# A change to a kernel

A Trainium2 kernel in Tile. Each change is traced through the code before it is run; then its result is given, and at the end why.

## The inputs

From the reference program:

~~~python
D_MODEL = 1024
BATCH = 1
SEQ = 256
DEPTH = 2
D_MIX = D_MODEL
HEAD_DIM = 64
A_HEADS = 6
A_DIM = A_HEADS * HEAD_DIM
IDX_HEADS = 4
IDX_DIM = 64
TOPK_MAX = 256
Q_BLOCK = 128
B_HEADS = 6
B_DK = 64
B_DV = 64
B_DIM = B_HEADS * B_DV
HGRN_CHUNK = 64
C_GROUPS = 4
C_DIM = D_MIX - A_DIM - B_DIM
C_GROUP_DIM = C_DIM // C_GROUPS
C_CHUNK = 128
ROPE_THETA = 10000.0
F_DENSE = 2816
N_EXPERTS = 8
TOP_K = 2
F_EXPERT = 3584
N_DENSE = (DEPTH + 1) // 2
N_MOE = DEPTH // 2
EPS = 1e-6
IN_WIDTHS = (A_DIM, HEAD_DIM, HEAD_DIM, IDX_HEADS * IDX_DIM, IDX_DIM, IDX_HEADS, B_HEADS * B_DK, B_HEADS * B_DK, B_HEADS * B_DV, B_HEADS * B_DV, 2 * C_DIM)
IN_DIM = sum(IN_WIDTHS)
kernel_name = "hybrid_dsa_hgrn2_gmlp_moe_block"
_drawn_inputs = setup_inputs
def setup_inputs(seed: int = 0) -> dict:
    key = jax.random.key(seed)
    ks = jax.random.split(key, 24)
    nrm = lambda k, shape, s: jax.random.normal(k, shape, jnp.float32) * s
    x = nrm(ks[0], (BATCH, SEQ, D_MODEL), 1.0)
    c = nrm(ks[1], (BATCH, D_MODEL), 1.0)
    offsets = jax.random.randint(ks[2], (BATCH, 1), 0, 4096, dtype=jnp.int32)
    positions = offsets + jnp.arange(SEQ, dtype=jnp.int32)[None, :]
    return {
        "x": x,
        "c": c,
        "positions": positions,
        "w_ada": nrm(ks[3], (DEPTH, D_MODEL, 6 * D_MODEL), 0.5 * D_MODEL ** -0.5),
        "b_ada": nrm(ks[4], (DEPTH, 6 * D_MODEL), 0.02),
        "g_norm_mix": 1.0 + nrm(ks[5], (DEPTH, D_MODEL), 0.02),
        "g_norm_ffn": 1.0 + nrm(ks[6], (DEPTH, D_MODEL), 0.02),
        "w_in": nrm(ks[7], (DEPTH, D_MODEL, IN_DIM), D_MODEL ** -0.5),
        "w_out": nrm(ks[8], (DEPTH, D_MIX, D_MODEL), D_MIX ** -0.5),
        "hgrn_lb_logits": nrm(ks[9], (DEPTH, B_HEADS * B_DK), 0.5),
        "hgrn_out_norm": 1.0 + nrm(ks[10], (DEPTH, B_DV), 0.02),
        "gmlp_vnorm_g": 1.0 + nrm(ks[11], (DEPTH, C_DIM), 0.02),
        "gmlp_vnorm_b": nrm(ks[12], (DEPTH, C_DIM), 0.02),
        "gmlp_w_s": nrm(ks[13], (DEPTH, C_GROUPS, C_CHUNK, C_CHUNK), C_CHUNK ** -0.5),
        "gmlp_b_s": 1.0 + nrm(ks[14], (DEPTH, C_GROUPS, C_CHUNK), 0.02),
        "ffn_w_gate": nrm(ks[15], (N_DENSE, D_MODEL, F_DENSE), D_MODEL ** -0.5),
        "ffn_w_up": nrm(ks[16], (N_DENSE, D_MODEL, F_DENSE), D_MODEL ** -0.5),
        "ffn_w_down": nrm(ks[17], (N_DENSE, F_DENSE, D_MODEL), F_DENSE ** -0.5),
        "moe_w_router": nrm(ks[18], (N_MOE, D_MODEL, N_EXPERTS), D_MODEL ** -0.5),
        "moe_w_gate": nrm(ks[19], (N_MOE, N_EXPERTS, D_MODEL, F_EXPERT), D_MODEL ** -0.5),
        "moe_w_up": nrm(ks[20], (N_MOE, N_EXPERTS, D_MODEL, F_EXPERT), D_MODEL ** -0.5),
        "moe_w_down": nrm(ks[21], (N_MOE, N_EXPERTS, F_EXPERT, D_MODEL), F_EXPERT ** -0.5),
        "g_final": 1.0 + nrm(ks[22], (D_MODEL,), 0.02),
    }
def setup_inputs(seed=0):
    import zlib
    import numpy as np
    out = dict(_drawn_inputs(seed))
    spreads = {}
    factors = {'g_norm_mix': 3.318,
     'g_norm_ffn': 3.084,
     'hgrn_out_norm': 7.275,
     'gmlp_vnorm_g': 8.0,
     'gmlp_vnorm_b': 23.982,
     'gmlp_b_s': 8.0,
     'g_final': 8.046}
    for name, (base, spread) in spreads.items():
        noise = np.random.default_rng([zlib.crc32(name.encode()), seed]).standard_normal(out[name].shape)
        drawn = base * np.exp(spread * noise) if base else spread * noise
        out[name] = __import__('jax').numpy.asarray(drawn.astype(out[name].dtype))
    for name, factor in factors.items():
        out[name] = (out[name] * factor).astype(out[name].dtype)
    return out
~~~

## The kernel

This version passes the check below. Parts that the changes do not touch are left out, as marked.

~~~python
import math
from contextlib import ExitStack
import concourse.bass as bass
import concourse.tile as tile
from concourse import mybir
from concourse._compat import with_exitstack
F32 = mybir.dt.float32
F32R = mybir.dt.float32r
BF16 = mybir.dt.bfloat16
I32 = mybir.dt.int32
U32 = mybir.dt.uint32
AF = mybir.ActivationFunctionType
OP = mybir.AluOpType
AX = mybir.AxisListType
PSUM = bass.MemoryType.PSUM
P = 128
S = 256
D = 1024
KC = D // P
NL = 2
F_DENSE = 2816
F_EXP = 3584
NE = 8
# ... lines 24 to 29 left out
GROUPS = "bf bg bq iq tb aq cu cv".split()
C_ID, C_TRI, C_ONE, C_IOTA = (P * i for i in range(4))
C_MEAN = 4 * P
C_I8 = C_MEAN + 1
C_HALF = C_I8 + NE
C_FRQ = C_HALF + 1
C_SGN = C_FRQ + 1
C_W = C_SGN + 1
F_SW32, F_SW64, F_INV, F_TRIL = (P * i for i in range(4))
F_RST = 4 * P
F_BLK = F_RST + S
F_W = F_BLK + 2
NEG = -1.0e30
ORDER = ["bf bg bq iq ada ada tb ada aq cu cv ada", "bf iq bq tb aq cu bg cv"]
# ... lines 44 to 51 stand in the diff
TWO_PI_A = 6.28125
TWO_PI_B = 0.0019350051879882812
TWO_PI_C = 2.0 * math.pi - TWO_PI_A - TWO_PI_B
@with_exitstack
def trunk(ctx: ExitStack, tc: tile.TileContext, I, out):
    nc = tc.nc
    V, A, G, T = nc.vector, nc.scalar, nc.gpsimd, nc.tensor
    base = ctx.enter_context(tc.tile_pool(name="base", bufs=1))
# ... lines 60 to 67 stand in the diff
    ps = ctx.enter_context(tc.tile_pool(name="ps", bufs=1, space=PSUM))
    def ph(name, w=512):
        return ps.tile([P, 512], F32, tag="ph", name=name, bufs=2)[:, :w]
    def pt(name, w=512):
        return ps.tile([P, 512], F32, tag="pt", name=name, bufs=2)[:, :w]
    def pb(name, w=512):
        return ps.tile([P, 512], F32, tag="pb", name=name, bufs=3)[:, :w]
    def pc(name, w=512):
        return ps.tile([P, 512], F32, tag="pc", name=name, bufs=1)[:, :w]
    late1 = hold.tile([P, 4096], F32, tag="late1", name="late1")
    late2 = hold.tile([P, 4096], F32, tag="late2", name="late2")
    def three(t, i, n=3):
        return t[:, i * S:(i + n) * S].rearrange("p (a s) -> p a s", a=n)
    qz_ = late1[:, :6 * S].rearrange("p (a e s) -> p a e s", a=3, e=2)
    hx_ = [three(late1, 6), three(late1, 9)]
    hb_ = three(late1, 12)
    cos_ = late1[:, 15 * S:]
    R_ = three(late2, 0, 6)
    lg_ = three(late2, 6, 6)
    vb_ = late2[:, 12 * S:15 * S].rearrange("p (t c) -> p t c", t=2)
    kB_ = late2[:, 15 * S:]
    def load_raw(src, name, cuts=1):
        n = 1
        for s in src.shape[1:]:
            n *= s
        t = rawp.tile([P, 4096], F32, tag="raw", name=name)
        v = t[:, :n]
        if len(src.shape) == 3:
            src = src.rearrange("p k n -> p (k n)")
        n //= cuts
        for i in range(cuts):
            nc.sync.dma_start(v[:, i * n:(i + 1) * n], src[:, i * n:(i + 1) * n])
        return v
    def late(ins):
        tc.keep_in_program_order(ins)
    def split(v, name, pin=False):
        n = v.shape[1]
        hi = wp.tile([P, 1024], F32R, tag="whi", name="h_" + name)[:, :n]
        lo = wp.tile([P, 1024], F32R, tag="wlo", name="l_" + name)[:, :n]
        A.copy(hi, v)
        x = V.tensor_tensor(lo, v, hi.bitcast(F32), op=OP.subtract)
        if pin:
            late(x)
        return hi, lo
    def mm3(o, a, b, first, last):
        T.matmul(o, a[0], b[0], start=first, stop=False)
        T.matmul(o, a[1], b[0], start=False, stop=False)
        T.matmul(o, a[0], b[1], start=False, stop=last)
    condb = fbase.tile([P, D], F32, name="condb")
    nc.sync.dma_start(condb, I["c"].to_broadcast([P, D]))
    bada = fbase.tile([P, NL, 48], F32, name="bada")
    A.dma_start(bada, I["b_ada"])
    gn = base.tile([P, 2 * NL + 1, KC], F32, name="gn")
    A.dma_start(gn, I["gn"])
    cst = base.tile([P, C_W], F32, name="cst")
    G.dma_start(cst, I["cst"])
    csf = fbase.tile([P, F_W], F32, name="csf")
    xT = base.tile([P, KC, S], F32, name="xT")
    A.dma_start(xT, I["xT"])
    posi = fp.tile([P, S], I32, tag="rz", name="posi", bufs=2)
    G.dma_start(posi, I["pos"].to_broadcast([P, S]))
    lbl = fbase.tile([P, NL, 3], F32, name="lbl")
    G.dma_start(lbl, I["lbl"])
    lmask = fbase.tile([P, len(FINE), 64], I32, name="lmask")
    gv = fbase.tile([P, NL, 2, 2], F32, name="gv")
    onorm = fbase.tile([P, NL], F32, name="onorm")
    wr = fbase.tile([P, KC, NE], F32, name="wr")
# ... lines 135 to 143 stand in the diff
    A.activation(condb, condb, AF.Silu)
    mods = [[(base if l else fbase).tile([P, KC], F32, name=f"mod{l}_{i}") for i in range(6)] for l in range(NL)]
    def ada(l, j):
        w = load_raw(I["w_ada"][l, j], f"ada{l}_{j}", 4 if l == 0 and j < 4 else 1)
        i, c = j // 2, 4 * (j % 2)
        m = mods[l][i]
        for q in range(4):
            sc = w[:, q * D:(q + 1) * D]
            V.tensor_tensor_reduce(sc, sc, condb, scale=1.0, scalar=0.0,
                                   op0=OP.mult, op1=OP.add, accum_out=m[:, c + q:c + q + 1])
        V.tensor_tensor(m[:, c:c + 4], m[:, c:c + 4], bada[:, l, 4 * j:4 * j + 4], op=OP.add)
    def ada_steps(l, j):
        w = load_raw(I["w_ada"][l, j], f"ada{l}_{j}")
# ... lines 157 to 159 left out
        for q in range(4):
            sc = w[:, q * D:(q + 1) * D]
            x = V.tensor_tensor_reduce(sc, sc, condb, scale=1.0, scalar=0.0,
                                       op0=OP.mult, op1=OP.add, accum_out=m[:, c + q:c + q + 1])
            late(x)
            if q < 3:
                yield
        V.tensor_tensor(m[:, c:c + 4], m[:, c:c + 4], bada[:, l, 4 * j:4 * j + 4], op=OP.add)
    def mod(l, i):
        return mods[l][i]
    class Norm:
        def __init__(self, name, bank=pc, tmp=None, direct=False):
            self.name, self.n, self.bank, self.route, self.direct = name, 0, bank, None, direct
            self.tmp = tmp or (lambda k: sml.tile([P, S], F32, tag="sq", name=f"sq{name}{k}", bufs=2))
        def mean(self, v, first, last):
            for t in range(2):
                T.matmul(self.acc[:, t:t + 1], v[:, t * P:(t + 1) * P], cst[:, C_MEAN:C_MEAN + 1],
                         start=first and t == 0, stop=last, skip_group_check=True)
        def square(self, k):
            first, last = self.n == 0, self.n == KC - 1
            if first:
                self.acc = self.bank("ms" + self.name)
            if first and not self.direct:
                s_ = self.sum = sml.tile([P, S], F32, tag="sqs", name="sqs" + self.name, bufs=1)
            else:
                s_ = self.tmp(k)
            A.activation(s_, xT[:, k], AF.Square)
            if self.direct:
                self.mean(s_, first, last)
            elif not first:
                V.tensor_tensor(self.sum, self.sum, s_, op=OP.add)
            if self.route is not None:
                for t in range(2):
                    T.matmul(self.acc[:, 8 + 8 * t:16 + 8 * t], xT[:, k, t * P:(t + 1) * P], self.route[:, k],
                             start=first and t == 0, stop=last, skip_group_check=True)
            if last and not self.direct:
                self.mean(self.sum, self.route is None, True)
            self.n += 1
        def rsqrt(self):
            return rsqrt(self.acc[:, 0:2], 2, self.name)
        def factor(self):
            y = self.rsqrt()
            rb = pb("rb" + self.name, S)
            for t in range(2):
                T.matmul(rb[:, t * P:(t + 1) * P], y[:, t:t + 1].to_broadcast([P, P]), ident, start=True, stop=True)
            return rb
    def norm_mod(norm, gain, sc, sh, name):
        rb = norm.factor()
        tc.no_sync_barrier()
        am = sml.tile([P, KC], F32, tag="am", name="am" + name)
        V.scalar_tensor_tensor(am, sc, 1.0, gain, op0=OP.add, op1=OP.mult)
        both = hold.tile([P, 2, KC, S], F32R, tag="hold", name="h" + name)
        hi, lo = both[:, 0], both[:, 1]
# ... lines 213 to 222 left out
        ang = sml.tile([P, S], F32, tag="sq", name="ang", bufs=2)
        n = sml.tile([P, S], F32, tag="sq", name="angn", bufs=2)
# ... lines 225 to 227 left out
        V.tensor_scalar(n, n, MAGIC, None, op0=OP.subtract)
# ... lines 229 to 233 left out
        A.activation(ct, ang, AF.Sin, scale=0.5)
        V.tensor_tensor(ct, ct, ct, op=OP.mult)
# ... lines 236 to 256 left out
    chosen, gated = set(), set()
    def tick(n=1):
        for _ in range(n):
# ... lines 260 to 267 left out
    early = {}
    def first_piece(w, ncol, name):
        early[name] = split(w[:, :D // ncol * ncol], f"{name}0")
    def pieces(w, ncol, name):
        kk = D // ncol
        for k in range(KC):
            if k % kk == 0:
                if k:
                    tick()
                piece = early.pop(name, None) or split(w[:, k * ncol:min(k + kk, KC) * ncol], f"{name}{k}")
            yield tuple(x[:, (k % kk) * ncol:(k % kk + 1) * ncol] for x in piece)
        tick()
    def proj_feat(w, h, ncol, name, put, late=False):
        bk = [pb(f"{name}p{c}") for c in range((ncol + S - 1) // S)]
        os = [bk[c // 2][:, (c % 2) * S:(c % 2) * S + S] for c in range(ncol // P)]
        rounds = (((0, 0), (1, 0)), ((0, 1),)) if late else (((0, 0), (1, 0), (0, 1)),)
        wks = pieces(w, ncol, name)
        for n, ij in enumerate(rounds):
# ... lines 286 to 290 left out
            for k, wk in enumerate(wks):
                for c, o in enumerate(os):
                    x, y = tuple(x[:, c * P:(c + 1) * P] for x in wk), (h[0][:, k], h[1][:, k])
                    for i, j in ij:
                        T.matmul(o, x[i], y[j], start=k + i + j + c % 2 == 0, stop=k == KC - 1 and j == 1,
                                 skip_group_check=True)
        for c, o in enumerate(os):
            put(c, o)
    def proj_tok(w, h, ncol, name, put):
        os = [pb(f"{name}p{t}", ncol) for t in range(2)]
# ... lines 301 to 327 left out
        for g2 in range(2):
# ... lines 329 to 340 left out
    def hgrn(l, qz, kkT, lf, at, vtok, sg, done):
# ... lines 342 to 357 left out
        V.tensor_tensor(bk, b, bk, op=OP.subtract)
# ... lines 359 to 422 left out
        for hp in range(3):
            o = bk[hp // 2][:, (hp % 2) * S:(hp % 2) * S + S]
            for e in range(2):
                rows = slice(64 * e, 64 * e + 64)
# ... lines 427 to 431 left out
            sq = sml.tile([P, S], F32, tag="sq", name=f"hsq{l}_{hp}", bufs=2)
# ... lines 433 to 438 left out
            rb = ph(f"hr{l}_{hp}", S)
# ... lines 440 to 446 left out
    def topk(l, R, kB, iws, bias):
        scores = {}
        for t in (1, 0):
# ... lines 450 to 452 left out
            for e in range(2):
                o = pt(f"ix{l}_{t}{e}").rearrange("p (a s) -> p a s", a=2)[:, :, :n]
                rows = slice(64 * e, 64 * e + 64)
# ... lines 456 to 459 left out
            sc = bias[t][:, :n]
# ... lines 461 to 475 left out
        def close(t):
            sc = scores[t]
# ... lines 478 to 488 left out
    def attend(l, t, R, kB, vtok, bias, oa):
# ... lines 490 to 499 left out
        sm = sml.tile([P, 6], F32, tag="sm", name=f"sm{l}_{t}")
        for e in range(2):
            hs = slice(3 * e, 3 * e + 3)
            rows = slice(64 * e, 64 * e + 64)
# ... lines 504 to 526 left out
        for e in range(2):
            rows = slice(64 * e, 64 * e + 64)
# ... lines 529 to 542 left out
    def mixers(l, h, adas, norm, nxt):
# ... lines 544 to 558 left out
        sg = fp.tile([P, 3, S], F32, tag="sg", name=f"sg{l}")
# ... lines 560 to 562 left out
        at = fp.tile([P, 2, 6, P], F32, tag="at", name=f"at{l}")
# ... lines 564 to 568 left out
        bias = [fp.tile([P, S], F32, tag="score", name=f"sc{l}_{t}", bufs=2) for t in range(2)]
# ... lines 570 to 596 left out
        def put_q(c, o):
            for e in range(2):
                rows = slice(64 * e, 64 * e + 64)
# ... lines 600 to 636 left out
        rest = [(j, ada_steps(l, j)) for j in adas]
# ... lines 638 to 642 left out
        def parts(ks, src, tags):
# ... lines 644 to 683 left out
    def accumulate(l, acc, mix, w, k):
# ... lines 685 to 689 left out
        for m in range(KC):
            o = acc[m % 4][:, (m // 4) * S:(m // 4) * S + S]
            sl = slice(m * P, m * P + P)
# ... lines 693 to 695 left out
    def add_gated(k, o, gate):
        V.scalar_tensor_tensor(xT[:, k], o, gate[:, k:k + 1], xT[:, k], op0=OP.mult, op1=OP.add)
# ... lines 698 to 702 left out
    def dense_ffn(h, gate, adas, norm, nxt):
        acc = [(ph, ph, pt, pt)[i](f"fa{i}") for i in range(4)]
        nf = F_DENSE // P
        def up(f):
# ... lines 707 to 728 left out
            ah = fp.tile([P, S], F32R, tag="score", name=f"fah{f}", bufs=2)
            al = sml.tile([P, S], F32R, tag="sq", name=f"fal{f}", bufs=2)
# ... lines 731 to 733 left out
        def down(f, w, ah, al):
            dn = split(w[:, 2 * D:3 * D], f"f{f}_2")
            for m in range(KC):
                o = acc[m % 4][:, (m // 4) * S:(m // 4) * S + S]
                sl = slice(m * P, m * P + P)
                first = f == 0 and m < 4
                T.matmul(o, dn[0][:, sl], ah, start=first, stop=False, skip_group_check=True)
                T.matmul(o, dn[1][:, sl], ah, start=False, stop=False, skip_group_check=True)
                T.matmul(o, dn[0][:, sl], al, start=False, stop=f == nf - 1, skip_group_check=True)
        prev = None
        na = len(adas)
        for f in range(nf):
# ... lines 746 to 748 left out
            prev = cur
# ... lines 750 to 752 left out
        down(nf - 1, *prev)
        for m in range(KC):
            add_gated(m, acc[m % 4][:, (m // 4) * S:(m // 4) * S + S], gate)
            norm.square(m)
    rt = {}
    def to_tokens(k):
        f, q = divmod(k, 4)
# ... lines 760 to 762 left out
        if q == 0:
            for t in range(2):
                rt["tok"][f, t] = ((ph, pt), (pt, pb))[f][t](f"ht{t}{f}")
        v = rt["v"][k // 6][:, k % 6]
        A.activation(v, xT[:, k], AF.Copy, scale=rt["am"][:, k:k + 1])
        for t in range(2):
            T.transpose(rt["tok"][f, t][:, q * P:(q + 1) * P], v[:, t * P:(t + 1) * P], ident)
    def warm(n, v):
        for _ in range(n):
            late(T.matmul(rt["idle"], ident, v, start=True, stop=True))
    def first_moe(norm):
        am = rt["am"] = base.tile([P, KC], F32, name="amr")
        V.scalar_tensor_tensor(am, mod(1, 4), 1.0, gn[:, 3], op0=OP.add, op1=OP.mult)
        o = pt("rsh", NE)
        v = fbase.tile([P, KC, NE], F32, name="rshk")
        V.tensor_tensor(v, wr, mod(1, 3).unsqueeze(2).to_broadcast([P, KC, NE]), op=OP.mult)
        u = fbase.tile([P, NE], F32, name="rshs")
        V.tensor_reduce(u, v.rearrange("p k e -> p e k"), axis=AX.X, op=OP.add)
        T.matmul(o, ones, u, start=True, stop=True)
        sh = rt["shift"] = base.tile([P, NE], F32, name="rshift")
        V.tensor_copy(sh, o)
# ... lines 784 to 805 stand in the diff
            for i in range(cuts):
                nc.sync.dma_start(t[:, i * n:(i + 1) * n], src[:, i * n:(i + 1) * n])
            return t
        weights = {}
        last = [(NE - 1, NB - 1, n) for n in "gud"] + [(NE - 1, NB - 2, "d")]
        def block(e, fb, n):
            if (e, fb, n) in weights:
                return weights.pop((e, fb, n))
# ... lines 814 to 822 stand in the diff
        lgs = mp.tile([P, 2, NE], F32, name="lgs")
        for t in range(2):
# ... lines 825 to 834 stand in the diff
        m8 = mp.tile([P, 2, 8], F32, name="rm8")
        ix = mp.tile([P, 2, 8], U32, name="rix")
        ixf = mp.tile([P, 2, 2], F32, name="rixf")
        wt = mp.tile([P, 2, 2], F32, name="rwt")
        oh = mp.tile([P, 2, NE], F32, name="roh")
        both = mp.tile([P, 2, NE], F32, name="rboth")
        i8 = cst[:, C_I8:C_I8 + NE]
        for t in range(2):
            V.max(m8[:, t], lgs[:, t])
            V.max_index(ix[:, t], m8[:, t], lgs[:, t])
        V.tensor_copy(ixf, ix[:, :, 0:2])
        i8b = i8.unsqueeze(1).to_broadcast([P, 2, NE])
        V.tensor_tensor(mask, i8b, ixf[:, :, 0:1].to_broadcast([P, 2, NE]), op=OP.is_equal)
        V.tensor_tensor(oh, i8b, ixf[:, :, 1:2].to_broadcast([P, 2, NE]), op=OP.is_equal)
        V.tensor_tensor(both, mask, oh, op=OP.add)
        pos = pc("pos", 2 * NE).rearrange("p (t e) -> p t e", t=2)
        tri = cst[:, C_TRI:C_TRI + P]
        T.matmul(pos[:, 0], tri, both[:, 0], start=True, stop=True)
        T.matmul(pos[:, 1], tri, both[:, 1], start=True, stop=False)
# ... lines 854 to 871 stand in the diff
        most = mp.tile([P, 1], F32, name="most")
        mosti = mp.tile([P, 1], I32, name="mosti")
        def gates():
            V.tensor_scalar(wt[:, :, 0], wt[:, :, 1], 1.0, None, op0=OP.add)
            V.reciprocal(wt[:, :, 0], wt[:, :, 0])
            V.tensor_tensor(wt[:, :, 1], wt[:, :, 1], wt[:, :, 0], op=OP.mult)
            for t in range(2):
                V.tensor_scalar(gate[:, t], mask[:, t], wt[:, t, 0:1], None, op0=OP.mult)
                V.scalar_tensor_tensor(gate[:, t], oh[:, t], wt[:, t, 1:2], gate[:, t], op0=OP.mult, op1=OP.add)
            n = pb("counts", NE)
            T.matmul(n, ones, both[:, 0], start=True, stop=False)
# ... lines 883 to 982 stand in the diff
        todo = []
        prev = None
# ... lines 985 to 1068 stand in the diff
    for k in range(KC):
        norm.square(k)
    for j in range(4):
        ada(0, j)
    for i, n in enumerate(ORDER[0].split()[:2]):
        g = GROUPS.index(n)
        win[0, g] = load_raw(I[f"w_in{g}"][0], f"win0_{g}", 4 if i == 0 else 1)
    for t, n in ((csf, "csf"), (lmask, "lmask"), (gv, "gv"), (onorm, "onorm"), (wr, "wr")):
        nc.sync.dma_start(t, I[n])
    for l in range(NL):
        h = norm_mod(norm, gn[:, l], mod(l, 1), mod(l, 0), f"m{l}")
        norm = Norm(f"f{l}", ph)
        mixers(l, h, list(range(4, 10)) if l == 0 else list(range(ADA1, 12)), norm,
               (lambda: [w_ffn(f) for f in range(2)]) if l == 0 else ahead_moe)
        if l == 0:
            h = norm_mod(norm, gn[:, 2 + l], mod(l, 4), mod(l, 3), f"f{l}")
            norm = Norm("m1", direct=True)
            dense_ffn(h, mod(l, 5), [(0, 10), (0, 11)] + [(1, j) for j in range(ADA1)], norm, lambda: ahead(1))
    front.close()
    moe(norm)
def constants():
# ... lines 1090 to 1094 left out
    c[:, C_MEAN] = 1.0 / D
# ... lines 1096 to 1098 left out
    c[:, C_I8:C_I8 + NE] = np.arange(NE)
# ... lines 1100 to 1112 left out
        same = i[:, None] // (2 * w) == t[None] // (2 * w)
        m[:, li] = same & (i[:, None] % (2 * w) < w)
    return c, f, m
def layout(x, c, positions, w_ada, b_ada, g_norm_mix, g_norm_ffn, w_in, w_out, hgrn_lb_logits, hgrn_out_norm,
# ... lines 1117 to 1122 left out
    a["xT"] = ac(x[0].T.reshape(KC, P, S).transpose(1, 0, 2))
    a["c"] = ac(c)
    a["pos"] = ac(positions.reshape(1, S))
    a["w_ada"] = ac(w_ada.reshape(NL, D, 12, 4, P).transpose(0, 2, 4, 3, 1).reshape(NL, 12, P, 4 * D))
    a["b_ada"] = ac(b_ada.reshape(NL, 48, P).transpose(2, 0, 1))
    g = np.concatenate([g_norm_mix, g_norm_ffn, g_final[None]])
    a["gn"] = ac(g.reshape(2 * NL + 1, KC, P).transpose(2, 0, 1))
    a["lbl"] = ac(hgrn_lb_logits.reshape(NL, 3, P).transpose(2, 0, 1))
# ... lines 1131 to 1134 left out
    for i, gr in enumerate(groups):
        w = np.concatenate(gr, 2)
        a[f"w_in{i}"] = ac(w.reshape(NL, KC, P, -1).transpose(0, 2, 1, 3))
    w = w_out.reshape(NL, KC, P, D)[:, [3, 4, 5, 6, 7, 0, 1, 2]]
    a["w_out"] = ac(w.reshape(NL, 2, 4, P, D).transpose(0, 1, 3, 2, 4).reshape(NL, 2, P, 4096))
    a["gv"] = ac(np.stack([gmlp_vnorm_g, gmlp_vnorm_b], 1).reshape(NL, 2, 2, P).transpose(3, 0, 1, 2))
    a["gbs"] = ac(gmlp_b_s.reshape(NL, 4, 1, P))
    a["gw"] = ac(gmlp_w_s.transpose(0, 3, 1, 2))
    nf = F_DENSE // P
    fg, fu = (w[0].reshape(KC, P, nf, P).transpose(2, 1, 0, 3).reshape(nf, P, D) for w in (ffn_w_gate, ffn_w_up))
    a["ffn"] = ac(np.concatenate([fg, fu, ffn_w_down[0].reshape(nf, P, D)], 2))
    a["wr"] = ac(moe_w_router[0].reshape(KC, P, NE).transpose(1, 0, 2))
    nb = F_EXP // 512
    for n, w in (("mg", moe_w_gate), ("mu", moe_w_up)):
        a[n] = ac(w[0].reshape(NE, KC, P, nb, 512).transpose(0, 3, 2, 1, 4))
    a["md"] = ac(moe_w_down[0].reshape(NE, nb, 4, P, D).transpose(0, 1, 3, 2, 4))
    return a
def kernel(**inputs):
    import numpy as _np
    import concourse.bacc as _bacc
# ... lines 1155 to 1166 stand in the diff
~~~

## The check

Each version is built for the chip and then run in the instruction-level simulator with its race detector on. The run must end, and the outputs must be finite and agree with the reference within bounds. A version can fail by a data race, a semaphore race, a deadlock, NaN or inf, wrong values, a read of memory that it has not written, or a refusal by the build. The simulator fills memory that was never written with NaN and refuses most reads of bytes that still belong to an earlier tile. Tile gives a tile its slot at its first write; tiles of one tag take their slots in the order in which the code first writes them, while other ready work may be reordered; a deadlock over slots is found when the kernel is built.

## Change 1, to the kernel above

~~~diff
--- before.py
+++ after.py
@@ -44,8 +44,9 @@
 AHEAD = 3
 ADA1 = 11
 PRIORITY = {"hgrn": 60}
-SPARE = (7, 15)
-CYCLE = "raw hold late1 raw raw late2 raw".split()
+CYCLE = "raw hold late1 raw raw late2 raw sp0 sp1 sp2".split()
+CAP = 96
+PARTS = [(1, 64, 0), (2, 32, 64)]
 NEXT = 4
 SENT = -3.0e38
 MAGIC = 12582912.0
@@ -60,8 +61,8 @@
     rawp = ctx.enter_context(tc.tile_pool(name="rawp", bufs=4))
     hold = ctx.enter_context(tc.tile_pool(name="hold", bufs=1))
     tiny = ctx.enter_context(tc.tile_pool(name="tiny", bufs=2))
-    wp = ctx.enter_context(tc.tile_pool(name="wp", bufs=4))
     front = ctx.enter_context(ExitStack())
+    wp = front.enter_context(tc.tile_pool(name="wp", bufs=4))
     fbase = front.enter_context(tc.tile_pool(name="fbase", bufs=1))
     fp = front.enter_context(tc.tile_pool(name="fp", bufs=1))
     sml = front.enter_context(tc.tile_pool(name="sml", bufs=2))
@@ -135,9 +136,9 @@
     ident = cst[:, C_ID:C_ID + P]
     ones = cst[:, C_ONE:C_ONE + P]
     iota = cst[:, C_IOTA:C_IOTA + P]
-    def rsqrt(x, n, name):
-        a = tiny.tile([P, n], F32, tag=f"rs_a{n}", name="rsa" + name)
-        y = tiny.tile([P, n], F32, tag=f"rs_y{n}", name="rsy" + name)
+    def rsqrt(x, n, name, pool=tiny):
+        a = pool.tile([P, n], F32, tag=f"rs_a{n}", name="rsa" + name)
+        y = pool.tile([P, n], F32, tag=f"rs_y{n}", name="rsy" + name)
         V.tensor_scalar(a, x, EPS, None, op0=OP.add)
         G.tensor_tensor(y, a, cst[:, C_HALF:C_HALF + 1].to_broadcast([P, n]), op=OP.pow)
         return y
@@ -784,22 +785,17 @@
         norm.route = sml.tile([P, KC, NE], F32, name="rw", bufs=1)
         V.tensor_tensor(norm.route, wr, am.unsqueeze(2).to_broadcast([P, KC, NE]), op=OP.mult)
     def ahead_moe():
-        w = load_raw(I["mg"][0, 0], "mg0_0")
-        early["w"] = w
-        early["g0_0_0"] = split(w[:, :1024], "g0_0_0")
+        early["w"] = load_raw(I["mg"][0, 0], "mg0_0")
     def moe(norm):
         NB = F_EXP // 512
         mst = ctx.enter_context(ExitStack())
         mp = mst.enter_context(tc.tile_pool(name="mp", bufs=1, reuse_waits="tile"))
         loads = []
         def load(src, name, cuts=1):
-            n = len(loads)
+            tag = CYCLE[len(loads) % len(CYCLE)]
             loads.append(name)
-            if n in SPARE:
-                t = mp.tile([P, 4096], F32, tag="spare", name=name)
-            else:
-                tag = CYCLE[(n - sum(x < n for x in SPARE)) % len(CYCLE)]
-                t = (rawp if tag == "raw" else hold).tile([P, 4096], F32, tag=tag, name=name)
+            pool = rawp if tag == "raw" else mp if tag[:2] == "sp" else hold
+            t = pool.tile([P, 4096], F32, tag=tag, name=name)
             if len(src.shape) == 3:
                 src = src.rearrange("p k n -> p (k n)")
             n = 4096 // cuts
@@ -814,9 +810,8 @@
             return load(I["m" + n][e, fb], f"m{n}{e}_{fb}", 4 if (e, fb, n) in last else 1)
         weights[0, 0, "g"] = early.pop("w")
         loads.append("mg0_0")
-        for x in "u0 g1 u1 d0 g2 u2 d1".split():
+        for x in "u0 g1 u1 d0 g2 u2 d1 g3 u3".split():
             weights[0, int(x[1]), x[0]] = block(0, int(x[1]), x[0])
-        perm = {}
         rt["idle"] = pb("idle", P)
         warm(WARM, norm.sum[:, :P])
         y = norm.rsqrt()
@@ -825,10 +820,10 @@
             V.scalar_tensor_tensor(lgs[:, t], norm.acc[:, 8 + 8 * t:16 + 8 * t], y[:, t:t + 1], rt["shift"],
                                    op0=OP.mult, op1=OP.add)
         tc.no_sync_barrier()
-        def select(e, first, name):
-            s = mp.tile([P, 2, P], F32R, tag="sel", name="sel" + name)
+        def select(at, e, n, name):
+            s = mp.tile([P, 2, P], F32, tag="sel", name="sel" + name, bufs=2)[:, :, :n]
             for t in range(2):
-                V.tensor_scalar(s[:, t], iota, float(first), posm[:, t, e:e + 1], op0=OP.add, op1=OP.is_equal)
+                V.tensor_scalar(s[:, t], iota[:, :n], at[:, t, e:e + 1], None, op0=OP.is_equal)
             return s
         mask = mp.tile([P, 2, NE], F32, name="mask")
         gate = mp.tile([P, 2, NE], F32, name="gate")
@@ -854,18 +849,17 @@
         T.matmul(pos[:, 1], ones, both[:, 0], start=False, stop=True)
         posm = mp.tile([P, 2, NE], F32, name="posm")
         V.tensor_scalar(posm, both, -4096.0, 4096.0, op0=OP.mult, op1=OP.add)
-        hth = mp.tile([P, 2, D], F32R, name="hth")
-        htl = mp.tile([P, 2, D], F32R, name="htl")
+        ht = mp.tile([P, 2, D], F32, name="ht")
         for f in range(2):
             for t in range(2):
                 o, sl = rt["tok"][f, t], slice(512 * f, 512 * f + 512)
-                A.activation(hth[:, t, sl], o, AF.Copy, scale=y[:, t:t + 1])
-                x = V.scalar_tensor_tensor(htl[:, t, sl], o, y[:, t:t + 1], hth[:, t, sl].bitcast(F32),
-                                           op0=OP.mult, op1=OP.subtract)
-                late(x)
+                if f == 0 or t == 0:
+                    A.activation(ht[:, t, sl], o, AF.Copy, scale=y[:, t:t + 1])
+                else:
+                    V.tensor_scalar(ht[:, t, sl], o, y[:, t:t + 1], None, op0=OP.mult)
             if f == 0:
                 V.tensor_tensor(posm, posm, pos[:, 0:2], op=OP.add)
-                first = select(0, 0, "e0")
+                first = select(posm, 0, CAP, "e0")
         V.tensor_tensor(wt[:, :, 1], m8[:, :, 1], m8[:, :, 0], op=OP.subtract)
         A.activation(wt[:, :, 1], wt[:, :, 1], AF.Exp)
         A.preload_act_table_set("silu_and_others")
@@ -883,100 +877,151 @@
             T.matmul(n, ones, both[:, 1], start=False, stop=True)
             V.tensor_reduce(most, n, axis=AX.X, op=OP.max)
             V.tensor_copy(mosti, most)
+        g5m = mp.tile([P, 512], F32, name="g5m")
+        g5x = mp.tile([P, S], F32, name="g5x")
+        grow = mp.tile([P, D], F32, name="grow")
+        xtok = mp.tile([P, 2, D], F32, name="xtok")
+        def rows(o, col, order, w):
+            n = len(order)
+            for j in range(n):
+                k = order[j] * w // P
+                ps_ = slice(j * P // n, (j + 1) * P // n)
+                for i in range(w // P):
+                    T.matmul(o[ps_, i * P:(i + 1) * P], col[:, k:k + 1].to_broadcast([P, P // n]), ident,
+                             start=True, stop=True, skip_group_check=True)
+                    k += 1
+        def row_steps():
+            def gated():
+                o = pc("g5")
+                rows(o, mod(1, 5), (0, 1), 512)
+                A.copy(g5m, o)
+                o = pb("g5x", S)
+                rows(o, mod(1, 5), (2, 3, 0, 1), S)
+                V.tensor_copy(g5x, o)
+            def final(f):
+                o = pc(f"gf{f}")
+                rows(o, gn[:, 4, 4 * f:4 * f + 4], (0,), 512)
+                A.copy(grow[:, f * 512:f * 512 + 512], o)
+            def tokens(t):
+                for f in range(2):
+                    o = (pc, pb)[f](f"xt{t}{f}")
+                    for q in range(4):
+                        T.transpose(o[:, q * P:(q + 1) * P], xT[:, 4 * f + q, t * P:(t + 1) * P], ident)
+                    (A.copy, V.tensor_copy)[f](xtok[:, t, f * 512:f * 512 + 512], o)
+            return [gated, lambda: tokens(0), lambda: tokens(1), lambda: final(0), lambda: final(1)]
         def gather4(s, f, name, bank=pc):
-            o = bank(f"ga{name}_{f}")
+            n = s.shape[2]
+            o = bank(f"ga{name}_{f}", 4 * n)
             for q in range(4):
-                k, n = 4 * f + q, 0
+                k = 4 * f + q
                 for t in range(2):
-                    for part in (hth, htl):
-                        T.matmul(o[:, q * P:(q + 1) * P], part[:, t, k * P:(k + 1) * P], s[:, t],
-                                 start=n == 0, stop=n == 3)
-                        n += 1
+                    T.matmul(o[:, q * n:(q + 1) * n], ht[:, t, k * P:(k + 1) * P], s[:, t], start=t == 0, stop=t == 1)
             return o.rearrange("p (k s) -> p k s", k=4)
-        def slot_gate(s, e, name):
-            o = pc("sg" + name, 1)
+        def gated_sel(at, e, parts, name):
+            s = mp.tile([P, 2, P], F32, tag="selg", name="selg" + name, bufs=2)
             for t in range(2):
-                T.matmul(o, s[:, t].bitcast(F32), gate[:, t, e:e + 1], start=t == 0, stop=t == 1)
-            g = mp.tile([P, 1], F32, tag="sgate" + name[0], name="sgs" + name, bufs=4)
-            V.tensor_copy(g, o)
+                c = 0
+                for r, n, first in parts:
+                    v, i = s[:, t, c:c + r * n], iota[:, first:first + n]
+                    if r > 1:
+                        v = v.rearrange("p (r n) -> p r n", r=r)
+                        i = i.unsqueeze(1).to_broadcast([P, r, n])
+                    V.tensor_scalar(v, i, at[:, t, e:e + 1], gate[:, t, e:e + 1], op0=OP.is_equal, op1=OP.mult)
+                    c += r * n
+            return s
+        def scatter_mat(ss, name):
+            o = pc("sm" + name, len(ss) * S)
+            for i, s in enumerate(ss):
+                for t in range(2):
+                    T.transpose(o[:, i * S + t * P:i * S + (t + 1) * P], s[:, t], ident)
+            g = mp.tile([P, 2, S], F32, tag="scat" + name[0], name="scat" + name)[:, :len(ss)]
+            A.copy(g.rearrange("p a s -> p (a s)"), o)
             return g
-        def scatter_mat(s, name):
-            o = pc("sm" + name, S)
-            for t in range(2):
-                T.transpose(o[:, t * P:(t + 1) * P], s[:, t].bitcast(F32), ident)
-            g = (mp.tile([P, S], F32R, tag="scat", name="scat" + name) if name[0] == "e" else
-                 mp.tile([P, 512], F32R, tag="atl", name="scat" + name, bufs=2)[:, :S])
-            A.copy(g, o)
-            return g
-        def scatter2(y, g, f, name, bank=pc, norm=None):
-            o = bank(f"sc{name}_{f}")
-            for i in range(2):
-                m = 2 * f + i
-                for n in range(2):
-                    T.matmul(o[:, i * S:(i + 1) * S], y[:, n, m * P:(m + 1) * P], g, start=n == 0, stop=n == 1)
-            for i in range(2):
-                add_gated(2 * f + i, o[:, i * S:(i + 1) * S], mod(1, 5))
-                if norm:
-                    norm.square(2 * f + i)
+        def add_tok(t, f, o):
+            x = xtok[:, t, f * 512:f * 512 + 512]
+            V.tensor_tensor(x, x, o, op=OP.add)
+        def scatter(ys, g, t, name):
+            for f in range(2):
+                o = (pc, pb)[f](f"sc{name}{t}{f}")
+                T.matmul(o, g[:, f, t * P:t * P + P], ys[:, f], start=True, stop=True)
+                add_tok(t, f, o)
         sels, hgs = {}, {}
         def gather_steps(e):
             def start():
-                sels[e] = select(e, 0, f"e{e}") if e else first
-                if e % 2:
-                    if not perm:
-                        perm["t"] = mp.tile([P, 4096], F32R, tag="spare", name="perm")
-                    hgs[e] = tuple(perm["t"][:, i:i + 1024].rearrange("p (k s) -> p k s", k=KC) for i in (2048, 3072))
-                else:
-                    hgs[e] = (mp.tile([P, KC, P], F32R, tag="hgh", name=f"hgh{e}"),
-                              mp.tile([P, KC, P], F32R, tag="hgl", name=f"hgl{e}"))
+                sels[e] = select(posm, e, CAP, f"e{e}") if e else first
+                hgs[e] = mp.tile([P, KC, CAP], F32, tag="hg", name=f"hg{e}", bufs=2)
             def half(f):
                 o = gather4(sels[e], f, f"e{e}", pc if e else pb)
                 for q in range(4):
                     k = 4 * f + q
                     sh = mod(1, 3)[:, k:k + 1]
-                    A.activation(hgs[e][0][:, k], o[:, q], AF.Identity, bias=sh)
-                    V.scalar_tensor_tensor(hgs[e][1][:, k], o[:, q], sh, hgs[e][0][:, k].bitcast(F32),
-                                           op0=OP.add, op1=OP.subtract)
+                    if q % 2:
+                        V.tensor_scalar(hgs[e][:, k], o[:, q], sh, None, op0=OP.add)
+                    else:
+                        A.activation(hgs[e][:, k], o[:, q], AF.Identity, bias=sh)
             return [start, lambda: half(0), lambda: half(1)]
+        def half(w, hg, name, bank):
+            o = bank("p" + name, S)
+            for k in range(KC):
+                for j in range(2):
+                    T.matmul(o[64 * j:64 * j + 64], hg[:, k, :64], w[:, k * 512 + j * S:k * 512 + j * S + S],
+                             start=k == 0, stop=k == KC - 1, skip_group_check=True)
+            return o
+        def rest(wg, wu, hg, name):
+            o = ph("r" + name, S)
+            for k in range(KC):
+                for j in range(4):
+                    w = (wu, wg)[j // 2]
+                    c = k * 512 + (j % 2) * S
+                    T.matmul(o[32 * j:32 * j + 32], hg[:, k, 64:CAP], w[:, c:c + S],
+                             start=k == 0, stop=k == KC - 1, skip_group_check=True)
+            return o
         def act(pg, pu, name):
-            a = mp.tile([P, 512], F32, tag="mact", name="a" + name, bufs=1)
+            a = mp.tile([P, S], F32, tag="mact", name="a" + name, bufs=2)
             A.activation(a, pg, AF.Silu)
             V.tensor_tensor(a, a, pu, op=OP.mult)
             return a
-        def half(w, hg, name, bank):
-            o = bank("p" + name)
-            for k in range(KC):
-                if k % 2 == 0:
-                    piece = early.pop(f"{name}_{k}", None) or split(w[:, k * 512:(k + 2) * 512], f"{name}_{k}")
-                hi, lo = (x[:, (k % 2) * 512:(k % 2) * 512 + 512] for x in piece)
-                mm3(o, (hg[0][:, k], hg[1][:, k]), (hi, lo), k == 0, k == KC - 1)
-            return o
-        def act_t(a, name):
-            o = pb("t" + name)
-            for c in range(4):
+        def act_rest(o, name):
+            a = mp.tile([P, S], F32, tag="ract", name="ar" + name, bufs=2)[:64]
+            A.activation(a, o[64:], AF.Silu)
+            V.tensor_tensor(a, a, o[:64], op=OP.mult)
+            return a
+        def act_t(a, ar, name):
+            o = pt("t" + name, 384)
+            for c in range(2):
                 T.transpose(o[:, c * P:(c + 1) * P], a[:, c * P:(c + 1) * P], ident)
-            ah = mp.tile([P, 512], F32R, tag="ath", name="ath" + name, bufs=2)
-            al = mp.tile([P, 512], F32R, tag="atl", name="atl" + name, bufs=2)
-            A.copy(ah, o)
-            V.tensor_tensor(al, o, ah.bitcast(F32), op=OP.subtract)
-            return ah, al
-        def down(e, fb, at, dn):
+            for c in range(2):
+                T.transpose(o[:, S + c * 64:S + c * 64 + 64], ar[:, c * P:(c + 1) * P], ident[:64, :64])
+            at = mp.tile([P, 384], F32, tag="at", name="at" + name, bufs=2)
+            A.copy(at, o)
+            return at
+        def down(e, fb, at, dn, dx):
             w = block(e, fb, "d")
-            for c in range(4):
-                hi, lo = split(w[:, c * D:(c + 1) * D], f"d{e}_{fb}_{c}")
-                sl = slice(c * P, c * P + P)
-                for f in range(2):
-                    ws = slice(f * 512, f * 512 + 512)
-                    mm3(dn[f], (at[0][:, sl], at[1][:, sl]), (hi[:, ws], lo[:, ws]),
-                        fb == 0 and c == 0, fb == NB - 1 and c == 3)
-        def finish(dn, g, name):
-            y = perm["t"][:, :2048].rearrange("p (a d) -> p a d", a=2)
+            for part in range(2):
+                for i in range(4):
+                    j, c = divmod(i, 2)
+                    first, end = fb == 0 and i == 0, fb == NB - 1 and i == 3
+                    if part == 0:
+                        for f in range(2):
+                            T.matmul(dn[64 * f:64 * f + 64], at[:, c * P + j * 64:c * P + j * 64 + 64],
+                                     w[:, i * D + f * 512:i * D + f * 512 + 512], start=first, stop=end,
+                                     skip_group_check=True)
+                    else:
+                        for q in range(4):
+                            T.matmul(dx[32 * q:32 * q + 32], at[:, S + c * 64 + j * 32:S + c * 64 + j * 32 + 32],
+                                     w[:, i * D + (q + 2) % 4 * S:i * D + (q + 2) % 4 * S + S], start=first, stop=end,
+                                     skip_group_check=True)
+        ys = mp.tile([P, 2, 512], F32, name="ys")
+        for f in range(2):
+            G.memset(ys[64 - 64 * f:128 - 64 * f, f], 0.0)
+        def finish(dn, dx):
             for f in range(2):
-                sl = slice(f * 512, f * 512 + 512)
-                A.activation(y[:, 0, sl], dn[f], AF.Copy, scale=g)
-                V.scalar_tensor_tensor(y[:, 1, sl], dn[f], g, y[:, 0, sl].bitcast(F32),
-                                       op0=OP.mult, op1=OP.subtract)
-            return y
+                r = slice(64 * f, 64 * f + 64)
+                V.tensor_tensor(ys[r, f], dn[r], g5m[r], op=OP.mult)
+                for i in range(2):
+                    r = slice(64 - 64 * f + 32 * i, 96 - 64 * f + 32 * i)
+                    V.tensor_tensor(ys[r, f, i * S:i * S + S], dx[r], g5x[r], op=OP.mult)
+            return ys
         for step in gather_steps(0):
             with tc.high_priority(offset=100):
                 step()
@@ -985,84 +1030,104 @@
         for b in range(NE * NB + 1):
             e, fb = divmod(b, NB)
             if b < NE * NB:
+                if b == 1:
+                    todo += row_steps()
                 if fb == NEXT and e + 1 < NE:
                     todo += gather_steps(e + 1)
                 if fb == 0:
                     hg = hgs[e]
-                    if e:
-                        sg = slot_gate(sels[e], e, f"e{e}")
-                pg = half(block(e, fb, "g"), hg, f"g{e}_{fb}", ph)
+                wg = block(e, fb, "g")
+                pg = half(wg, hg, f"g{e}_{fb}", ph)
             if prev:
-                at = act_t(prev[2], f"{prev[0]}_{prev[1]}")
+                at = act_t(prev[2], prev[3], f"{prev[0]}_{prev[1]}")
             if b < NE * NB:
-                pu = half(block(e, fb, "u"), hg, f"u{e}_{fb}", pt)
+                wu = block(e, fb, "u")
+                pu = half(wu, hg, f"u{e}_{fb}", pt)
                 a = act(pg, pu, f"{e}_{fb}")
+                ar = act_rest(rest(wg, wu, hg, f"{e}_{fb}"), f"{e}_{fb}")
                 if not b:
                     gates()
-                    sg = slot_gate(sels[e], e, f"e{e}")
             if prev:
                 if fb == NEXT:
-                    sm = scatter_mat(sels[e], f"e{e}")
+                    sm = scatter_mat([gated_sel(posm, e, p, f"{i}{e}") for i, p in enumerate((PARTS, PARTS[::-1]))], f"e{e}")
                 if prev[1] == 0:
-                    dn = [pb(f"dn{prev[0]}_{f}") for f in range(2)]
-                down(prev[0], prev[1], at, dn)
+                    dn, dx = pb(f"dn{prev[0]}"), pb(f"dx{prev[0]}", S)
+                down(prev[0], prev[1], at, dn, dx)
                 if prev[1] == NB - 1 and prev[0] < NE - 1:
-                    y = finish(dn, prev[3], f"e{prev[0]}")
-                    todo = [lambda f=f, y=y, sm=sm, n=prev[0]: scatter2(y, sm, f, f"e{n}")
-                            for f in range(4)] + todo
-            if todo:
-                todo.pop(0)()
+                    y = finish(dn, dx)
+                    todo = [lambda t=t, y=y, sm=sm, n=prev[0]: scatter(y, sm, t, f"e{n}") for t in range(2)] + todo
+            for _ in range(2 if b < NB else 1):
+                if todo:
+                    todo.pop(0)()
             if b < NE * NB:
-                prev = (e, fb, a, sg)
+                prev = (e, fb, a, ar)
         rv = nc.values_load(mosti[0:1, 0:1], min_val=0, max_val=S)
-        with tc.If(rv > P):
-            overflow(select, gather4, slot_gate, scatter_mat, scatter2, act, finish, mp)
-        y = finish(dn, prev[3], f"e{NE - 1}")
-        sq = rawp.tile([P, 4096], F32, tag="raw", name="sqfin")
-        norm = Norm("fin", pb, lambda k: sq[:, k * S:(k + 1) * S], True)
-        for f in range(4):
-            scatter2(y, sm, f, f"e{NE - 1}", (ph, pt)[f % 2], norm)
-        rb = norm.factor()
+        with tc.If(rv > CAP):
+            overflow(CAP, select, gather4, gated_sel, scatter_mat, add_tok, rows, posm, mp)
+            with tc.If(rv > CAP + P):
+                overflow(CAP + P, select, gather4, gated_sel, scatter_mat, add_tok, rows, posm, mp)
+        y = finish(dn, dx)
+        ss = mp.tile([P, 2], F32, name="ss")
         fo = rawp.tile([P, 4096], F32, tag="raw", name="fo")
-        for k in range(KC):
-            o = fo[:, k * S:(k + 1) * S]
-            V.scalar_tensor_tensor(o, xT[:, k], gn[:, 4, k:k + 1], rb, op0=OP.mult, op1=OP.mult)
-            nc.sync.dma_start(out[:, k], o)
+        for t in range(2):
+            scatter(y, sm, t, f"e{NE - 1}")
+            x, o = xtok[:, t], fo[:, t * D:(t + 1) * D]
+            A.activation(o, x, AF.Square, scale=1.0 / 32, accum_out=ss[:, t:t + 1])
+            r = rsqrt(ss[:, t:t + 1], 1, f"fin{t}", mp)
+            for f in range(2):
+                sl = slice(f * 512, f * 512 + 512)
+                V.scalar_tensor_tensor(o[:, sl], x[:, sl], r, grow[:, sl], op0=OP.mult, op1=OP.mult)
+                nc.sync.dma_start(out[t, :, sl], o[:, sl])
         mst.close()
-    def overflow(select, gather4, slot_gate, scatter_mat, scatter2, act, finish, mp):
+    def overflow(first, select, gather4, gated_sel, scatter_mat, add_tok, rows, posm, mp):
+        pm = mp.tile([P, 2, NE], F32, tag="pmo", name=f"pmo{first}")
+        room = mp.tile([P, 4096], F32, tag="sp0", name=f"room{first}")
+        V.tensor_scalar(pm, posm, float(-first), None, op0=OP.add)
+        g5, hg, y = (room[:, i * D:(i + 1) * D] for i in range(3))
+        hg = hg.rearrange("p (k s) -> p k s", k=KC)
+        a, at = (room[:, 3 * D + i * 512:3 * D + i * 512 + 512] for i in range(2))
+        for f in range(2):
+            o = ph(f"g5o{first}_{f}")
+            rows(o, mod(1, 5)[:, 4 * f:4 * f + 4], (0,), 512)
+            A.copy(g5[:, f * 512:f * 512 + 512], o)
         for e in range(NE):
-            s = select(e, P, f"o{e}")
-            hg = mp.tile([P, KC, P], F32, tag="hgh", name=f"ohg{e}")
+            n = f"o{first}_{e}"
+            s = select(pm, e, P, n)
             for f in range(2):
-                o = gather4(s, f, f"o{e}")
+                o = gather4(s, f, n)
                 for q in range(4):
                     k = 4 * f + q
                     A.activation(hg[:, k], o[:, q], AF.Identity, bias=mod(1, 3)[:, k:k + 1])
-            g, sm = slot_gate(s, e, f"o{e}"), scatter_mat(s, f"o{e}")
-            dn = [bank(f"odn{e}") for bank in (ph, pt)]
+            sm = scatter_mat([gated_sel(pm, e, [(1, P, 0)], n)], n)
+            dn = [bank("dn" + n) for bank in (ph, pt)]
             for fb in range(F_EXP // 512):
-                name = f"o{e}_{fb}"
+                name = f"{n}_{fb}"
                 v = []
-                for n, src, bank in (("g", I["mg"], ph), ("u", I["mu"], pt)):
-                    w = load_raw(src[e, fb], f"m{n}{name}")
-                    o = bank(f"p{n}{name}")
+                for m, src, bank in (("g", I["mg"], ph), ("u", I["mu"], pt)):
+                    w = load_raw(src[e, fb], f"m{m}{name}")
+                    o = bank(f"p{m}{name}")
                     for k in range(KC):
                         T.matmul(o, hg[:, k], w[:, k * 512:(k + 1) * 512], start=k == 0, stop=k == KC - 1)
                     v.append(o)
-                a = act(v[0], v[1], name)
+                A.activation(a, v[0], AF.Silu)
+                V.tensor_tensor(a, a, v[1], op=OP.mult)
                 o = pc("t" + name)
                 for c in range(4):
                     T.transpose(o[:, c * P:(c + 1) * P], a[:, c * P:(c + 1) * P], ident)
-                at = mp.tile([P, 512], F32, tag="ath", name="ath" + name, bufs=2)
                 A.copy(at, o)
                 w = load_raw(I["md"][e, fb], f"md{name}")
                 for c in range(4):
                     for f in range(2):
                         T.matmul(dn[f], at[:, c * P:(c + 1) * P], w[:, c * D + f * 512:c * D + f * 512 + 512],
                                  start=fb == 0 and c == 0, stop=fb == F_EXP // 512 - 1 and c == 3)
-            y = finish(dn, g, f"o{e}")
-            for f in range(4):
-                scatter2(y, sm, f, f"o{e}")
+            for f in range(2):
+                sl = slice(f * 512, f * 512 + 512)
+                V.tensor_tensor(y[:, sl], dn[f], g5[:, sl], op=OP.mult)
+            for t in range(2):
+                for f in range(2):
+                    o = pc(f"sc{n}{t}{f}")
+                    T.matmul(o, sm[:, 0, t * P:(t + 1) * P], y[:, f * 512:f * 512 + 512], start=True, stop=True)
+                    add_tok(t, f, o)
     ropet["t"] = rope_tables()
     lower_bounds()
     norm = Norm("m0")
@@ -1155,12 +1220,12 @@
     import concourse.tile as _tile
     from concourse.bass_utils import run_bass_kernel_spmd as _run
     arrays = layout(**{k: _np.asarray(v) for k, v in inputs.items()})
-    nc = _bacc.Bacc("TRN2", target_bir_lowering=False, num_devices=1)
+    nc = _bacc.Bacc("TRN2", target_bir_lowering=False, num_devices=1, dynamic_dma_scratch_size=4096)
     args = {k: nc.dram_tensor(f"in_{k}_dram", v.shape, mybir.dt.from_np(v.dtype), kind="ExternalInput").ap()
             for k, v in arrays.items()}
-    out = nc.dram_tensor("out_0_dram", (P, KC, S), F32, kind="ExternalOutput").ap()
+    out = nc.dram_tensor("out_0_dram", (2, P, D), F32, kind="ExternalOutput").ap()
     with _tile.TileContext(nc, schedule_with_timeline_sim=True) as tc:
         trunk(tc, args, out)
     r = _run(nc, [{f"in_{k}_dram": v for k, v in arrays.items()}], core_ids=[0])
     o = r.results[0]["out_0_dram"]
-    return _np.ascontiguousarray(o.transpose(2, 1, 0)).reshape(1, S, D)
+    return _np.ascontiguousarray(o).reshape(1, S, D)
~~~

### Trace

1. Hunks in order.
- Constants: `CYCLE` grows to ten tags with `sp0 sp1 sp2`; `CAP = 96`; `PARTS` describes slot columns.
- Pool `wp` moves into `front`, so it closes before `moe`.
- `rsqrt` takes a pool.
- `ahead_moe` no longer splits; `load` picks `rawp`, `mp` or `hold` by tag; nine blocks are prefetched.
- `select` takes a position tensor and a width; `hth/htl` become one F32 `ht`.
- New `g5m`, `g5x`, `grow`, `xtok`, `rows`, `row_steps`, `gated_sel`, `scatter`, `rest`, `act_rest`, and `ys` with two memsets; `dn` is one bank and `dx` half a bank, both tag `pb`.
- Main loop, overflow (now nested), the final norm in token layout, DRAM output `(2, P, D)`, and a DMA scratch of 4096.

2. Is `wp` used after `front.close()`? `split` is its only printed allocator. The new `half`, `rest`, `down` and `overflow` read raw F32 weights, and `ahead_moe` only calls `load_raw`. Closed.

3. Does SBUF fit? Bytes per partition of the new `mp`: `sp0..2` 49152, `sel` 2048, router tiles about 640, `ht` 8192, `g5m/g5x/grow/xtok` 15360, `selg` 2048, `scate`+`scato` 4096, `hg` 2×3072 = 6144, `mact/ract/at` 2048+2048+3072 = 7168, `ys` 4096, `ss`/`rs_*1`/`pmo` about 160. The sum is 99104. `rawp` is 65536 and `hold` 49152. Printed `base` is xT 8192 + cst 2096 + about 416 = 10704, and `tiny` about 128. Total 224624.
The Trainium skill's SBUF page gives 224 KiB active less a 16 KiB DMA carveout. If the argument shrinks that carveout to 4096, the limit is about 225,100 and about 500 remain. The old sum is 65536 + 49152 + 10832 + `wp` 32768 + `mp` 54144 = 212432 against about 212,800, leaving about 400. Unseen persistent tiles are therefore at most about 400, below about 500. It fits, narrowly, assuming 32-byte padding for small tiles.

4. Can the weight rotation deadlock? `loads` holds `mg0_0` at index 0. Then u0 takes hold, g1 late1, u1 raw, d0 raw, g2 late2, u2 raw, d1 sp0, g3 sp1, u3 sp2. Index 10, d2, takes raw, freed by `mg0_0`; g4 takes hold after u0; u4 late1 after g1; d3 raw after u1. The loop consumes g(b), u(b), d(b-1), the same order as loading. `wg` now lives until `rest` in the same trip, before the `d` request. Each load waits for a block consumed ten places earlier, so no cycle arises.

5. Do `half` and `rest` line up? `half` puts column half j at partitions 64j, for slots 0–63. `rest` puts `wu` at partitions 0–63 and `wg` at 64–127, for slots 64–95. `act_rest` applies Silu to `o[64:]` into partitions 0–63, then multiplies by `o[:64]`: gate and up are matched. `start=k == 0` is issued once per column position; the PSUM page states that the clear covers the bank on the written quadrants only, and positions 64j and 32j are disjoint quadrants. No partial sum is lost.

6. `act_t`: `at[:, c*P + j*64 + s]` holds weight row j·256 + c·128 + x. `down` with i = 2j+c takes `w[:, i*D...]`: i=0 is rows 0–127, i=2 (j=1,c=0) rows 256–383, i=3 rows 384–511. The rest part uses S + c·64 + j·32, width up to 384. The `ar` transpose has 64 input rows with `ident[:64,:64]`. These match.

7. `dx[32*q]` holds output block (q+2)%4, so quadrants 0..3 hold blocks 2,3,0,1. `finish` f=0: rows 64–95 go to columns 0–255 (block 0), rows 96–127 to 256–511 (block 1). For f=1, rows 0–31 give block 2 and rows 32–63 block 3. `g5x` order `(2, 3, 0, 1)` agrees; `g5m` has gate blocks 0–3 then 4–7 in the two partition halves. The halves of `ys` that `dn` does not reach are the two memset rectangles: rows 64–127 of f=0, rows 0–63 of f=1. Their complementary column blocks stay zero across experts.

8. `gated_sel` with `PARTS`: columns 0–63 are slots 0–63, columns 64–127 slots 64–95 twice; reversed for f=1. The duplicated slots meet the two `dx` blocks, each zero outside its own columns, so the product adds each feature once.

9. Are producers first? At b=1 `row_steps` adds five entries; two pops per trip run gated and tokens(0), then tokens(1) and final(0), then final(1) at b=3. Gather steps of expert 1 run at b=4 and 5. First `finish` and `scatter` are at b=7, after `g5m`, `g5x` and `xtok` are written. Later experts scatter at fb 0 and 1 and gather at fb 4, 5, 6, so `hgs[e]` exists at its first `half`. `gate` is written at b=0, `gated_sel` first reads it at b=4.

10. PSUM slots: `pb` has three; `dn` and `dx` hold two, and `g5x`, `xt` or `sc` take the third. `pc` carries one short-lived tile; `scatter_mat` fills 2·256 = 512 columns. `ph` alternates pg and r, `pt` t and pu. In overflow, `ph` and `pt` each hold one `dn` plus one projection, while outer `dn`/`dx` stay in `pb`. No hold exceeds its count.

11. Operands: VectorE reads at most one PSUM input in each new op (`dn` with SBUF `g5m`, `dx` with `g5x`), start partitions are equal, GpSimd touches only SBUF. Matmul output positions 0/32/64/96 are those the TensorE page names. Pointer scalars of `gated_sel` are both F32. Same-bank accesses from two engines fall within one tile, which Tile serializes.

12. Counts above 96: the first block handles positions 96–223 via `pm = posm - 96`, the nested one 224–255. `room` splits into g5, hg, y of 1024 and a, at of 512: 4096. `scato` is apart from the live `scate`. Whether unseen builder code objects to a nested If cannot be told.

13. Final norm: Square with scale 1/32 sums to x²/1024, the mean; EPS is added in `rsqrt`; `grow` is the gain per feature in every partition. `out[t, :, sl]` is token t·128+p, so the reshape is right. The in-place use of `o` is ordered through tile `fo`.

14. `norm.sum` of `sml` is read by `warm` after `front.close()`, with three `sp` loads issued before it. The loads are the first `mp` tiles, whereas `sml` is the last front pool. Front's sizes are left out, so overlap cannot be formed from the printed lines; `reuse_waits="tile"` points to waits on the old tile's accessors, and `warm` needs none of those loads.

15. Weighing: indices, slots and flags close. The riskiest new access is `scatter` reading all of `ys`, closed by `G.memset(ys[64 - 64 * f:128 - 64 * f, f], 0.0)` together with `finish`. What remains is the narrow space margin, the nested If and step 14. The forecast is a pass.

Verdict before the run: it passes the check (chance of passing: 77 in 100).

### Result

The version passed the check. It also gave the right result on a Trainium2 chip.

## Why change 1 passed

A near version deadlocked:

~~~text
DeadlockException: Deadlock detected!
Tile scato96_0_12524 (needed by I-12473, BassTileConditionalBlock from kernel.py::1063) is waiting for a slot of tag 'scat' of pool 'mp' (bufs=1); all of that tag's slots are held by scate7_12166.
If the tiles on a line above must be live at the same time, raise bufs= for their tag or give some of them another tag.
  line 1225, in kernel: with _tile.TileContext(nc, schedule_with_timeline_sim=True) as tc:
~~~

From that version to this one (the hunks that bear on the fault; 8 others are left out):

~~~diff
--- before.py
+++ after.py
@@ -931,5 +935,5 @@
                 for t in range(2):
                     T.transpose(o[:, i * S + t * P:i * S + (t + 1) * P], s[:, t], ident)
-            g = mp.tile([P, 2, S], F32, tag="scat", name="scat" + name)[:, :len(ss)]
+            g = mp.tile([P, 2, S], F32, tag="scat" + name[0], name="scat" + name)[:, :len(ss)]
             A.copy(g.rearrange("p a s -> p (a s)"), o)
             return g
@@ -1063,7 +1065,7 @@
         with tc.If(rv > CAP):
             overflow(CAP, select, gather4, gated_sel, scatter_mat, add_tok, rows, posm, mp)
-        with tc.If(rv > CAP + P):
-            overflow(CAP + P, select, gather4, gated_sel, scatter_mat, add_tok, rows, posm, mp)
-        y = finish(dn, dx, f"e{NE - 1}")
+            with tc.If(rv > CAP + P):
+                overflow(CAP + P, select, gather4, gated_sel, scatter_mat, add_tok, rows, posm, mp)
+        y = finish(dn, dx)
         ss = mp.tile([P, 2], F32, name="ss")
         fo = rawp.tile([P, 4096], F32, tag="raw", name="fo")
@@ -1097,5 +1099,5 @@
                     k = 4 * f + q
                     A.activation(hg[:, k], o[:, q], AF.Identity, bias=mod(1, 3)[:, k:k + 1])
-            sm = scatter_mat([gated_sel(pm, e, P, 0, n)], n)
+            sm = scatter_mat([gated_sel(pm, e, [(1, P, 0)], n)], n)
             dn = [bank("dn" + n) for bank in (ph, pt)]
             for fb in range(F_EXP // 512):
~~~

The riskiest place is the slot of the last expert's scatter matrix. `sm` for expert 7 is made at `fb == NEXT`, but its last reader is `scatter(y, sm, t, f"e{NE - 1}")`, which the code places after `with tc.If(rv > CAP):`. Inside that block `overflow` calls `scatter_mat` again with names such as `o96_0`. With one tag and bufs=1, the inner tile needs a slot that cannot be released until after the block.

The near version had exactly this: `tag="scat"`. Its message names `scato96_0`, needed by the `BassTileConditionalBlock`, waiting for a slot of tag `scat` that `scate7` holds.

Here `tag="scat" + name[0]` gives `scate` to the main path and `scato` to overflow, so the two tiles no longer compete. Successive overflow experts, and the nested call, may share `scato`, because each one's last read precedes the next one's first write.

The rule comes from the message and the code: a tile live across a conditional block must not hold the only slot of a tag in which another tile is first written inside it. The other printed differences (the nested If, the arguments of `finish` and of `gated_sel`) are not what the message names, and 8 hunks are not printed. In the kernel before the change, `scatter_mat` already used `scat` for names starting with `e` and `atl` with bufs=2 otherwise, which kept the two apart.

The trace in hindsight. The forecast was right. Step 12 decided it: "`scato` is apart from the live `scate`", though it stated this in half a line and did not follow the final `scatter` after the If. No step's conclusion is shown false. The recounts give 99104 bytes for `mp` and, with the step's terms, 224624 in total, about 500 below the limit, and about 400 spare before the change. Step 3 leaves `cst` at 2096 bytes, which is not a multiple of 32; padded to 2112 the total is 224640 and both margins are 16 smaller, so its comparison still holds. Step 3 rested on assumed padding and unseen tiles, step 12 on unseen builder code for the nested If, and step 14 on front sizes left out. The result settles that the space fits, that the nested If builds, and that step 14's reuse did no harm in the checked run. Whether any run had a count above 96 is not shown, so this evidence does not show that the values of the overflow path were tested.

To carry over. When a conditional block allocates through a helper also used outside it, list the tiles written before the block and read after it, and check that none holds the only slot of a tag in which the block first writes another tile.
